# A change to a kernel

A Trainium2 kernel in Tile for eight cores. Each change is traced through the code before it is run; then its result is given, and at the end why.

## The inputs

From the reference program:

~~~python
D_MODEL = 2048
BATCH = 1
SEQ = 512
DEPTH = 1
ATT_HEADS = 8
ATT_HEAD_DIM = 128
ATT_WIDTH = ATT_HEADS * ATT_HEAD_DIM
DILATION_PATTERNS = ((128, 1), (512, 4), (2048, 16))
BLOCK = 128
MLSTM_HEADS = 4
MLSTM_HEAD_DIM = 256
MLSTM_WIDTH = MLSTM_HEADS * MLSTM_HEAD_DIM
MLSTM_CHUNK = 64
CONV_WIDTH = 4
NORM_EPS = 1e-6
IN_SPLITS = (ATT_WIDTH,) * 4 + (MLSTM_WIDTH,) * 5 + (2 * MLSTM_HEADS, D_MODEL, D_MODEL)
IN_COLS = sum(IN_SPLITS)
kernel_name = 'hybrid_dilated_attn_mlstm_block'
_drawn_inputs = setup_float32
def setup_float32(seed: int = 0) -> dict:
    key = jax.random.key(0)
    ks = jax.random.split(key, 16)
    nrm = jax.random.normal
    f32 = jnp.float32
    x = nrm(ks[0], (BATCH, SEQ, D_MODEL), f32)
    c = nrm(ks[1], (BATCH, D_MODEL), f32)
    norm_gain = 1.0 + 0.02 * nrm(ks[2], (DEPTH, D_MODEL), f32)
    w_ada = nrm(ks[3], (DEPTH, D_MODEL, 3 * D_MODEL), f32) * (0.5 * D_MODEL ** -0.5)
    b_ada = 0.02 * nrm(ks[4], (DEPTH, 3 * D_MODEL), f32)
    w_in = nrm(ks[5], (DEPTH, D_MODEL, IN_COLS), f32) * (D_MODEL ** -0.5)
    b_i = 0.1 * nrm(ks[6], (DEPTH, MLSTM_HEADS), f32)
    b_f = jnp.linspace(3.0, 6.0, MLSTM_HEADS, dtype=f32)[None] + 0.1 * nrm(ks[7], (DEPTH, MLSTM_HEADS), f32)
    b_gate_if = jnp.concatenate([b_i, b_f], axis=-1)
    conv_w = nrm(ks[8], (DEPTH, CONV_WIDTH, 2 * MLSTM_WIDTH), f32) * (CONV_WIDTH ** -0.5)
    conv_b = 0.02 * nrm(ks[9], (DEPTH, 2 * MLSTM_WIDTH), f32)
    mlstm_norm_gain = 1.0 + 0.02 * nrm(ks[10], (DEPTH, MLSTM_WIDTH), f32)
    w_proj_attn = nrm(ks[11], (DEPTH, ATT_WIDTH, D_MODEL), f32) * (ATT_WIDTH ** -0.5)
    w_proj_mlstm = nrm(ks[12], (DEPTH, MLSTM_WIDTH, D_MODEL), f32) * (MLSTM_WIDTH ** -0.5)
    w_out = nrm(ks[13], (DEPTH, D_MODEL, D_MODEL), f32) * (D_MODEL ** -0.5)
    final_gain = 1.0 + 0.02 * nrm(ks[14], (D_MODEL,), f32)
    return {'x': x, 'c': c, 'norm_gain': norm_gain, 'w_ada': w_ada, 'b_ada': b_ada, 'w_in': w_in,
            'b_gate_if': b_gate_if, 'conv_w': conv_w, 'conv_b': conv_b,
            'mlstm_norm_gain': mlstm_norm_gain, 'w_proj_attn': w_proj_attn,
            'w_proj_mlstm': w_proj_mlstm, 'w_out': w_out, 'final_gain': final_gain}
def setup_float32(seed=0):
    import zlib
    import numpy as np
    out = dict(_drawn_inputs(seed))
    spreads = {}
    factors = {'norm_gain': 8.0,
     'b_ada': 3.777,
     'conv_b': 200.0,
     'mlstm_norm_gain': 105.792,
     'final_gain': 19.955}
    for name, (base, spread) in spreads.items():
        noise = np.random.default_rng([zlib.crc32(name.encode()), seed]).standard_normal(out[name].shape)
        drawn = base * np.exp(spread * noise) if base else spread * noise
        out[name] = __import__('jax').numpy.asarray(drawn.astype(out[name].dtype))
    for name, factor in factors.items():
        out[name] = (out[name] * factor).astype(out[name].dtype)
    return out
def setup_inputs():
    return {k: jnp.asarray(v).astype(jnp.bfloat16) for k, v in setup_float32(0).items()}
~~~

## The kernel

This version passes the check below.

~~~python
import numpy as np
import concourse.bass as bass
from concourse import mybir
BF = mybir.dt.bfloat16
F32 = mybir.dt.float32
ACT = mybir.ActivationFunctionType
ALU = mybir.AluOpType
AX = mybir.AxisListType
GROUPS = [list(range(8))]
EPS = 1e-6
def input_shard_spec():
    return {}
def kernel(tc, ins, outs):
    nc = tc.nc
    import ml_dtypes
    ident_np = np.eye(128, dtype=np.float32)
    c_i = np.arange(512)[None, :]
    p_i = np.arange(128)[:, None]
    delta = 384 + p_i - c_i
    cnt = ((delta >= 0) & (delta <= 128)).astype(np.float32)
    cnt += ((delta >= 0) & (delta % 4 == 0)).astype(np.float32)
    cnt += ((delta >= 0) & (delta % 16 == 0)).astype(np.float32)
    lcnt = np.where(cnt > 0, np.log(np.maximum(cnt, 1.0)), -1e30).astype(np.float32)
    slopes = 2.0 ** (-np.arange(1, 9, dtype=np.float32))
    slopes_np = -np.broadcast_to(slopes.reshape(4, 1, 2), (4, 128, 2)).astype(np.float32)
    tri_np = (p_i <= np.arange(128)[None, :]).astype(ml_dtypes.bfloat16)
    c_identb = nc.inline_tensor(ident_np.astype(ml_dtypes.bfloat16), name="c_identb")
    c_identf = nc.inline_tensor(ident_np, name="c_identf")
    c_delta = nc.inline_tensor(delta.astype(np.float32), name="c_delta")
    c_lcnt = nc.inline_tensor(lcnt, name="c_lcnt")
    c_slope = nc.inline_tensor(np.ascontiguousarray(slopes_np), name="c_slope")
    c_tri = nc.inline_tensor(tri_np, name="c_tri")
    x, cvec, w_ada, w_in = ins["x"], ins["c"], ins["w_ada"], ins["w_in"]
    import contextlib
    st = contextlib.ExitStack()
    with st:
        cp = st.enter_context(tc.sbuf_pool(name="const", bufs=1))
        wp = st.enter_context(tc.sbuf_pool(name="wring", bufs=14))
        RS = [128, 16, 264]
        wk = st.enter_context(tc.sbuf_pool(name="work", bufs=2))
        ps = st.enter_context(tc.psum_pool(name="ps", bufs=5))
        pa = st.enter_context(tc.psum_pool(name="pa", bufs=3))
        big = []
        def load(out, in_, depth=3):
            d = nc.sync.dma_start(out=out, in_=in_)
            if len(big) >= depth:
                tc.add_manual_dep(
                    d.ins, big[-depth].ins.name,
                    mybir.DependencyInfo(mybir.DependencyClass.Sync, mybir.DependencyReason.DATA),
                    reason="queue depth")
            big.append(d)
            return d
        def small(out, in_):
            return nc.scalar.dma_start(out=out, in_=in_)
        ct = cp.tile([128, 16], BF, name="ct")
        identb = cp.tile([128, 128], BF, name="identb")
        prow = cp.tile([80, 128], BF, name="prow")
        wa_view = w_ada[0].rearrange("(p k) c -> p k c", p=128)
        xt, wa = [], []
        ET = mybir.EngineType
        def load_x(i):
            if i % 2 == 0:
                xh = wp.tile(RS, BF, name=f"xh{i}", tag="w")
                load_x.cur = xh[:].rearrange("p a b -> p (a b)")[:, 0:4096].rearrange("p (a b) -> p a b", a=2)
            load(load_x.cur[:, i % 2, :], x[0][i * 128:(i + 1) * 128, :], depth=3)
            xt.append(load_x.cur[:, i % 2, :])
        with tc.manual_schedule(engines={ET.SP, ET.Activation}):
            for i in range(3):
                load_x(i)
            small(identb[:], c_identb[:, :])
            small(ct[:], cvec[0].rearrange("(p k) -> p k", p=128))
            small(prow[0:16, :], ins["norm_gain"][0].rearrange("(a b) -> a b", b=128))
            small(prow[16:64, :], ins["b_ada"][0].rearrange("(a b) -> a b", b=128))
            small(prow[64:80, :], ins["final_gain"].rearrange("(a b) -> a b", b=128))
            pid = nc.partition_id()
            pair = nc.s_assert_within(pid >> 1, 0, 3)
            role = nc.s_assert_within(pid & 1, 0, 1)
            for i in range(2):
                t = wp.tile(RS, BF, name=f"wa{i}", tag="w")
                for hh in range(2):
                    load(t[:, hh * 8:(hh + 1) * 8, 0:256],
                         wa_view[:, hh * 8:(hh + 1) * 8, bass.ds(pid * 256 + i * 2048, 256)])
                wa.append(t)
            load_x(3)
        crow = cp.tile([6, 512], BF, name="crow")
        nc.gpsimd.memset(crow[:], 0.0)
        bif = cp.tile([128, 8], BF, name="bif")
        identf = cp.tile([128, 128], F32, name="identf")
        slope = cp.tile([128, 2], F32, name="slope")
        tri = cp.tile([128, 128], BF, name="tri")
        def mids():
            nc.sync.dma_start(out=slope[:], in_=c_slope[bass.ds(pair, 1), :, :].rearrange("a p c -> (a p) c"))
            for qk in range(2):
                nc.sync.dma_start(out=crow[0:4, qk * 256:(qk + 1) * 256],
                                  in_=ins["conv_w"][0][:, bass.ds(pair * 256 + qk * 1024, 256)])
                nc.sync.dma_start(out=crow[4:5, qk * 256:(qk + 1) * 256],
                                  in_=ins["conv_b"][:, bass.ds(pair * 256 + qk * 1024, 256)])
            nc.sync.dma_start(out=crow[5:6, 0:256], in_=ins["mlstm_norm_gain"][:, bass.ds(pair * 256, 256)])
            nc.sync.dma_start(out=bif[:], in_=ins["b_gate_if"][0:1, :].partition_broadcast(128))
            nc.sync.dma_start(out=tri[:], in_=c_tri[:, :])
            nc.sync.dma_start(out=identf[:], in_=c_identf[:, :])
        wv = w_in[0].rearrange("(kt p) c -> p kt c", p=128)
        offs = [pair * 256 + role * 4096,
                pair * 256 + 1024 + role * 4096,
                pair * 256 + 2048 + role * 4096,
                pair * 256 + 3072 + role * 4096,
                (pair * 512 + 9224) * (1 - role) + (pair * 256 + 8192) * role,
                (pair * 512 + 9480) * (1 - role) + (pair * 512 + 11528) * role,
                pair * 512 + 11272]
        offs[4] = pair * 512 + 9224 - role * (pair * 256 + 1032)
        offs[5] = pair * 512 + 9480 + role * 2048
        offs = [nc.s_assert_within(o, 0, 13320 - 256) for o in offs]
        pieces = []
        for j in range(7):
            t = wp.tile(RS, BF, name=f"win{j}", tag="w")
            if j == 1:
                mids()
            if j == 2:
                nc.sync.dma_start(out=t[:, :, 256:264], in_=wv[:, :, 9216:9224])
            n = 4 if j == 0 else 2
            for hh in range(n):
                load(t[:, hh * 16 // n:(hh + 1) * 16 // n, 0:256],
                     wv[:, hh * 16 // n:(hh + 1) * 16 // n, bass.ds(offs[j], 256)])
            pieces.append(t)
        wag = wp.tile(RS, BF, name="wag", tag="w")
        for hh in range(2):
            load(wag[:, hh * 8:(hh + 1) * 8, 0:256], wa_view[:, hh * 8:(hh + 1) * 8, bass.ds(pid * 256 + 4096, 256)])
        xmy = wk.tile([64, 2048], BF, name="xmy", tag="y", bufs=3)
        load(xmy[:], x[0][bass.ds(pid * 64, 64), :])
        wpa = ins["w_proj_attn"][0].rearrange("(kt p) c -> p kt c", p=128)
        wpm = ins["w_proj_mlstm"][0].rearrange("(kt p) c -> p kt c", p=128)
        wo = ins["w_out"][0].rearrange("(kt p) c -> p kt c", p=128)
        wproj, wout = [], []
        for j in range(8):
            t = wp.tile(RS, BF, name=f"wpr{j}", tag="w")
            load(t[:, 0:8, 0:256], wpa[:, :, j * 256:(j + 1) * 256])
            load(t[:, 8:16, 0:256], wpm[:, :, j * 256:(j + 1) * 256])
            wproj.append(t)
        for j in range(8):
            t = wp.tile(RS, BF, name=f"wou{j}", tag="w")
            for hh in range(2):
                load(t[:, hh * 8:(hh + 1) * 8, 0:256], wo[:, hh * 8:(hh + 1) * 8, j * 256:(j + 1) * 256])
            wout.append(t)
        ET = mybir.EngineType
        hT = cp.tile([128, 16, 512], BF, name="hT", tag="hT")
        ss = cp.tile([128, 8], F32, name="ss")
        rstd = cp.tile([128, 4], F32, name="rstd")
        neghalf = cp.tile([128, 4], F32, name="neghalf")
        pcol = cp.tile([128, 80], F32, name="pcol")
        b1 = cp.tile([128, 16], F32, name="b1")
        modsh = cp.tile([128, 4], F32, name="modsh")
        modall = cp.tile([128, 8, 4], F32, name="modall")
        modA = cp.tile([128, 16], F32, name="modA")
        modS = cp.tile([128, 16], F32, name="modS")
        junk = cp.tile([128, 1], F32, name="junk")
        ys, mss = [], []
        def sq(i, n):
            y = wk.tile([128, 2048], BF, name="y", tag="y", bufs=3)
            ms = wk.tile([128, 1], F32, name="ms", tag="ms", bufs=4)
            nc.scalar.activation(out=y[:, 0:n], in_=xt[i][:, 0:n], func=ACT.Square, accum_out=ss[:, i:i + 1])
            nc.vector.scalar_tensor_tensor(out=y[:, n:2048], in0=xt[i][:, n:2048], scalar=1.0,
                                           in1=xt[i][:, n:2048], op0=ALU.mult, op1=ALU.mult, accum_out=ss[:, 4 + i:5 + i])
            ys.append(y)
            mss.append(ms)
        def msq(i):
            ms = mss[i]
            nc.vector.tensor_tensor(out=ms[:], in0=ss[:, i:i + 1], in1=ss[:, 4 + i:5 + i], op=ALU.add)
            nc.vector.tensor_scalar(out=ms[:], in0=ms[:], scalar1=1.0 / 2048, scalar2=EPS,
                                    op0=ALU.mult, op1=ALU.add)
            nc.gpsimd.tensor_tensor(out=rstd[:, i:i + 1], in0=ms[:], in1=neghalf[:, 0:1], op=ALU.pow)
        def yy(i, n):
            nc.vector.tensor_scalar(out=ys[i][:, 0:n], in0=xt[i][:, 0:n], scalar1=rstd[:, i:i + 1], scalar2=None, op0=ALU.mult)
            if n < 2048:
                nc.scalar.activation(out=ys[i][:, n:2048], in_=xt[i][:, n:2048], func=ACT.Copy, scale=rstd[:, i:i + 1])
        tps = {}
        def tr(i):
            for g in range(4):
                tp = ps.tile([128, 4, 128], BF, name="tp", tag="mm")
                tps[(i, g)] = tp
                for k in range(4):
                    kt = g * 4 + k
                    nc.tensor.transpose(tp[:, k, :], ys[i][:, kt * 128:(kt + 1) * 128], identb[:])
        def ev(i):
            for g in range(4):
                dst = hT[:, g * 4:(g + 1) * 4, i * 128:(i + 1) * 128]
                if g % 2 == 0:
                    nc.vector.tensor_copy(dst, tps[(i, g)][:])
                else:
                    nc.scalar.copy(dst, tps[(i, g)][:])
        with tc.manual_schedule(engines={ET.PE, ET.Activation, ET.DVE, ET.Pool}):
            nc.gpsimd.memset(neghalf[:], -0.5)
            nc.scalar.activation(out=junk[:], in_=neghalf[:, 0:1], func=ACT.Tanh)
            sq(0, 1024)
            msq(0)
            sq(1, 1408)
            yy(0, 2048)
            tr(0)
            msq(1)
            ev(0)
            yy(1, 2048)
            sq(2, 1408)
            tr(1)
            msq(2)
            ev(1)
            yy(2, 2048)
            tr(2)
            pcol_ps = pa.tile([128, 80], BF, name="pcol_ps", tag="pa")
            nc.tensor.transpose(pcol_ps[:], prow[:], identb[0:80, 0:80])
            ev(2)
            nc.vector.tensor_copy(pcol[:], pcol_ps[:])
            nc.vector.tensor_scalar(out=b1[:], in0=pcol[:, 32:48], scalar1=1.0, scalar2=None, op0=ALU.add)
            mod_ps = pa.tile([128, 4], F32, name="mod_ps", tag="pa")
            for i in range(2):
                for m in range(2):
                    for k in range(16):
                        nc.tensor.matmul(mod_ps[:, i * 2 + m:i * 2 + m + 1], lhsT=wa[i][:, k, m * 128:(m + 1) * 128],
                                         rhs=ct[:, k:k + 1], start=(k == 0), stop=(k == 15))
            nc.vector.tensor_copy(modsh[:], mod_ps[:])
            with tc.collective(replica_groups=GROUPS, shared_outs=[modall[:]], sems=1) as cc:
                (r,) = cc.sems
                inc = cc.remote_dma_broadcast_einops(modall[:], modsh[:], remote_sem=r, repeat="R p f -> S p R f")
                sq(3, 1024)
                msq(3)
                yy(3, 1536)
                tr(3)
                ev(3)
                cc.wait_inc(r, inc, acquire=[modall[:]])
            nc.vector.tensor_tensor(out=modA[:].rearrange("p (r j) -> p r j", j=2), in0=modall[:, :, 2:4],
                                    in1=b1[:].rearrange("p (r j) -> p r j", j=2), op=ALU.add)
            nc.vector.tensor_tensor(out=modA[:], in0=modA[:], in1=pcol[:, 0:16], op=ALU.mult)
            nc.vector.tensor_tensor(out=modS[:].rearrange("p (r j) -> p r j", j=2), in0=modall[:, :, 0:2],
                                    in1=pcol[:, 16:32].rearrange("p (r j) -> p r j", j=2), op=ALU.add)
            for kt in range(16):
                if kt % 3 != 2:
                    nc.vector.tensor_scalar(out=hT[:, kt, :], in0=hT[:, kt, :], scalar1=modA[:, kt:kt + 1],
                                            scalar2=modS[:, kt:kt + 1], op0=ALU.mult, op1=ALU.add)
                else:
                    nc.scalar.activation(out=hT[:, kt, :], in_=hT[:, kt, :], func=ACT.Identity, scale=modA[:, kt:kt + 1],
                                         bias=modS[:, kt:kt + 1])
            ccol_ps = pa.tile([128, 4, 6], BF, name="ccol_ps", tag="pa")
            for i in range(4):
                nc.tensor.transpose(ccol_ps[:, i, :], crow[:, i * 128:(i + 1) * 128], identb[0:6, 0:6])
            ccol = cp.tile([128, 4, 6], F32, name="ccol")
            nc.vector.tensor_copy(ccol[:], ccol_ps[:])
        def projT(piece, c0):
            p = ps.tile([128, 512], F32, name="pj", tag="mm")
            for k in range(16):
                nc.tensor.matmul(p[:], lhsT=piece[:, k, c0:c0 + 128], rhs=hT[:, k, :], start=(k == 0), stop=(k == 15))
            return p
        def projN(piece, tt, n):
            p = ps.tile([128, n], F32, name="pn", tag="mm")
            for k in range(16):
                nc.tensor.matmul(p[:], lhsT=hT[:, k, tt * 128:(tt + 1) * 128], rhs=piece[:, k, 0:n],
                                 start=(k == 0), stop=(k == 15))
            return p
        u = cp.tile([128, 8, 2, 64], BF, name="u")
        gsh = cp.tile([128, 8, 6, 64], BF, name="gsh")
        def gate_tiles(lst):
            for slot, (pc, c0) in enumerate(lst):
                p = projT(pieces[pc], c0)
                nc.scalar.activation(out=gsh[:, :, slot, :], in_=p[:].rearrange("p (s t) -> p s t", t=64),
                                     func=ACT.Tanh, scale=0.5)
        with tc.If(role == 0) as cmp:
            with tc.sbuf_pool(name="attn", bufs=1) as ap, tc.sbuf_pool(name="attn2", bufs=2) as ap2:
                lcnt_t = ap.tile([128, 512], F32, name="lcnt")
                delta_t = ap.tile([128, 512], F32, name="delta")
                small(delta_t[:], c_delta[:, :])
                small(lcnt_t[:], c_lcnt[:, :])
                bias = []
                for h in range(2):
                    b = ap.tile([128, 512], F32, name=f"bias{h}")
                    nc.vector.scalar_tensor_tensor(out=b[:], in0=delta_t[:], scalar=slope[:, h:h + 1], in1=lcnt_t[:],
                                                   op0=ALU.mult, op1=ALU.add)
                    bias.append(b)
                qT, kT, sz = [], [], []
                for h in range(2):
                    t = ap.tile([128, 512], BF, name=f"qT{h}")
                    nc.scalar.copy(t[:], projT(pieces[0], h * 128)[:])
                    qT.append(t)
                for h in range(2):
                    t = ap.tile([128, 512], BF, name=f"kT{h}")
                    nc.scalar.copy(t[:], projT(pieces[1], h * 128)[:])
                    kT.append(t)
                vt = ap.tile([128, 4, 256], BF, name="vt")
                for tt in range(4):
                    nc.scalar.copy(vt[:, tt, :], projN(pieces[2], tt, 256)[:])
                PT = []
                for h in range(2):
                    pt = ap.tile([128, 4, 512], BF, name=f"PT{h}")
                    PT.append(pt)
                    for tt in range(4):
                        n = (tt + 1) * 128
                        sp = pa.tile([128, n], F32, name="sp", tag="pa")
                        nc.tensor.matmul(sp[:], lhsT=qT[h][:, tt * 128:(tt + 1) * 128], rhs=kT[h][:, 0:n],
                                         start=True, stop=True)
                        sm = ap2.tile([128, n], F32, name="sm", tag="sm")
                        nc.vector.scalar_tensor_tensor(out=sm[:], in0=sp[:], scalar=128.0 ** -0.5,
                                                       in1=bias[h][:, 512 - n:512], op0=ALU.mult, op1=ALU.add)
                        nm = ap2.tile([128, 1], F32, name="nm", tag="nm")
                        nc.vector.tensor_reduce(out=nm[:], in_=sm[:], axis=AX.X, op=ALU.max, negate=True)
                        pr = ap2.tile([128, n], BF, name="pr", tag="pr")
                        den = ap2.tile([128, 1], F32, name="den", tag="den")
                        nc.scalar.activation(out=pr[:], in_=sm[:], func=ACT.Exp, bias=nm[:], accum_out=den[:])
                        rd = ap2.tile([128, 1], F32, name="rd", tag="rd")
                        nc.vector.reciprocal(rd[:], den[:])
                        pn = ap2.tile([128, n], BF, name="pn2", tag="pn2")
                        nc.vector.tensor_scalar(out=pn[:], in0=pr[:], scalar1=rd[:], scalar2=0.5,
                                                op0=ALU.mult, op1=ALU.mult)
                        tp = pa.tile([128, tt + 1, 128], BF, name="ptp", tag="pa")
                        for s in range(tt + 1):
                            nc.tensor.transpose(tp[:, s, :], pn[:, s * 128:(s + 1) * 128], identb[:])
                        nc.vector.tensor_copy(pt[:, 0:tt + 1, tt * 128:(tt + 1) * 128], tp[:])
                for h in range(2):
                    p = projT(pieces[3], h * 128)
                    th = ap.tile([128, 512], BF, name=f"th{h}")
                    nc.scalar.activation(out=th[:], in_=p[:], func=ACT.Tanh, scale=0.5)
                    s = ap.tile([128, 512], BF, name=f"sz{h}")
                    nc.vector.scalar_tensor_tensor(out=s[:], in0=th[:], scalar=1.0, in1=p[:], op0=ALU.add, op1=ALU.mult)
                    sz.append(s)
                for h in range(2):
                    op = pa.tile([128, 512], F32, name="op", tag="pa")
                    for s in range(4):
                        nc.tensor.matmul(op[:, s * 128:512], lhsT=vt[:, s, h * 128:(h + 1) * 128],
                                         rhs=PT[h][:, s, s * 128:512], start=(s == 0), stop=(s == 3))
                    nc.vector.tensor_tensor(out=u[:, :, h, :], in0=op[:].rearrange("p (s t) -> p s t", t=64),
                                            in1=sz[h][:].rearrange("p (s t) -> p s t", t=64), op=ALU.mult)
                gate_tiles([(4, 0), (4, 128), (5, 0), (5, 128), (6, 0), (6, 128)])
        with cmp.Else():
            with tc.sbuf_pool(name="ml", bufs=1) as mp, tc.sbuf_pool(name="ml2", bufs=2) as mp2:
                nc.gpsimd.memset(gsh[:, :, 2:6, :], 0.0)
                hg = mp.tile([128, 2], F32, name="hg")
                nc.vector.tensor_scalar(out=hg[:].rearrange("p (a b) -> p a b", b=1), in0=ccol[:, 0:2, 5:6], scalar1=0.5,
                                        scalar2=None, op0=ALU.mult)
                ones1 = mp.tile([1, 128], F32, name="ones1")
                nc.gpsimd.memset(ones1[:], 1.0)
                onesr = mp.tile([1, 512], F32, name="onesr")
                nc.gpsimd.memset(onesr[:], 1.0)
                va = mp.tile([128, 4, 257], BF, name="va")
                nc.gpsimd.memset(va[:, :, 256:257], 1.0)
                qk = []
                def conv(i):
                    p = projT(pieces[i // 2], (i % 2) * 128)
                    acc = mp2.tile([128, 512], F32, name="acc", tag="acc")
                    nc.scalar.activation(out=acc[:], in_=p[:], func=ACT.Identity, scale=ccol[:, i, 3:4], bias=ccol[:, i, 4:5])
                    for d in range(1, 4):
                        nc.vector.scalar_tensor_tensor(out=acc[:, d:], in0=p[:, 0:512 - d], scalar=ccol[:, i, 3 - d:4 - d],
                                                       in1=acc[:, d:], op0=ALU.mult, op1=ALU.add)
                    th = mp2.tile([128, 512], BF, name="cth", tag="cth")
                    nc.scalar.activation(out=th[:], in_=acc[:], func=ACT.Tanh, scale=0.5)
                    t = mp.tile([128, 512], BF, name=f"qk{i}")
                    nc.vector.scalar_tensor_tensor(out=t[:], in0=th[:], scalar=1.0, in1=acc[:], op0=ALU.add, op1=ALU.mult)
                    qk.append(t)
                for i in range(4):
                    conv(i)
                ifs = mp.tile([128, 4, 8], F32, name="ifs")
                for tt in range(4):
                    p = projN(pieces[2], tt, 264)
                    nc.scalar.copy(va[:, tt, 0:256], p[:, 0:256])
                    nc.vector.tensor_tensor(out=ifs[:, tt, :], in0=p[:, 256:264], in1=bif[:], op=ALU.add)
                ig = mp.tile([128, 4], F32, name="ig")
                fg = mp.tile([128, 4], F32, name="fg")
                nc.vector.tensor_copy(ig[:].rearrange("p (a b) -> p a b", b=1), ifs[:, :, bass.ds(pair, 1)])
                nc.vector.tensor_copy(fg[:].rearrange("p (a b) -> p a b", b=1), ifs[:, :, bass.ds(pair + 4, 1)])
                ab = mp.tile([128, 4], F32, name="ab")
                nc.vector.scalar_tensor_tensor(out=ab[:], in0=fg[:], scalar=-1.0, in1=fg[:], op0=ALU.mult, op1=ALU.max)
                nc.scalar.activation(out=ab[:], in_=ab[:], func=ACT.Exp, scale=-1.0)
                nc.vector.tensor_scalar(out=ab[:], in0=ab[:], scalar1=1.0, scalar2=None, op0=ALU.add)
                nc.scalar.activation(out=ab[:], in_=ab[:], func=ACT.Ln)
                lf = mp.tile([128, 4], F32, name="lf")
                nc.vector.scalar_tensor_tensor(out=lf[:], in0=fg[:], scalar=0.0, in1=ab[:], op0=ALU.min, op1=ALU.subtract)
                to = mp.tile([128, 4, 256], BF, name="to")
                def oproj(tt):
                    p = projN(pieces[3], tt, 256)
                    nc.scalar.activation(out=to[:, tt, :], in_=p[:], func=ACT.Tanh, scale=0.5)
                lfr = pa.tile([1, 512], F32, name="lfr", tag="pa")
                igr = pa.tile([1, 512], F32, name="igr", tag="pa")
                for tt in range(4):
                    nc.tensor.transpose(lfr[:, tt * 128:(tt + 1) * 128], lf[:, tt:tt + 1], identf[:])
                for tt in range(4):
                    nc.tensor.transpose(igr[:, tt * 128:(tt + 1) * 128], ig[:, tt:tt + 1], identf[:])
                Br = mp.tile([1, 512], F32, name="Br")
                nc.vector.tensor_tensor_scan(Br[:], onesr[:], lfr[:], 0.0, ALU.mult, ALU.add)
                ar = mp.tile([1, 512], F32, name="ar")
                nc.vector.tensor_tensor(out=ar[:], in0=igr[:], in1=Br[:], op=ALU.subtract)
                nMr = mp.tile([1, 512], F32, name="nMr")
                nc.vector.tensor_tensor_scan(nMr[:], ar[:], ar[:], 0.0, ALU.max, ALU.max)
                nc.vector.tensor_scalar(out=nMr[:], in0=nMr[:], scalar1=-1.0, scalar2=None, op0=ALU.mult)
                er = Br
                nc.vector.tensor_tensor(out=er[:], in0=nMr[:], in1=Br[:], op=ALU.subtract)
                nc.scalar.activation(out=er[:], in_=er[:], func=ACT.Exp)
                nMp = pa.tile([128, 512], F32, name="nMp", tag="pa")
                nc.tensor.matmul(nMp[:], lhsT=ones1[:], rhs=nMr[:], start=True, stop=True)
                nMb = mp.tile([128, 512], F32, name="nMb")
                nc.scalar.copy(nMb[:], nMp[:])
                colp = pa.tile([128, 8], F32, name="colp", tag="pa")
                for tt in range(4):
                    nc.tensor.transpose(colp[:, tt:tt + 1], ar[:, tt * 128:(tt + 1) * 128], identf[0:1, 0:1])
                for tt in range(4):
                    nc.tensor.transpose(colp[:, 4 + tt:5 + tt], er[:, tt * 128:(tt + 1) * 128], identf[0:1, 0:1])
                col = mp.tile([128, 8], F32, name="col")
                nc.vector.tensor_copy(col[:, 0:4], colp[:, 0:4])
                nc.vector.tensor_scalar(out=col[:, 4:8], in0=colp[:, 4:8], scalar1=2.0, scalar2=None, op0=ALU.mult)
                for tt in range(4):
                    oproj(tt)
                W = []
                for s in range(4):
                    n = 512 - s * 128
                    dm = mp2.tile([128, n], F32, name="dm", tag="dm")
                    nc.vector.tensor_scalar(out=dm[:], in0=nMb[:, s * 128:512], scalar1=col[:, s:s + 1], scalar2=0.0,
                                            op0=ALU.add, op1=ALU.min)
                    D = mp2.tile([128, n], BF, name="D", tag="D")
                    nc.scalar.activation(out=D[:], in_=dm[:], func=ACT.Exp)
                    nc.vector.tensor_tensor(out=D[:, 0:128], in0=D[:, 0:128], in1=tri[:], op=ALU.mult)
                    sp = pa.tile([128, n], F32, name="sp2", tag="pa")
                    for e in range(2):
                        nc.tensor.matmul(sp[:], lhsT=qk[2 + e][:, s * 128:(s + 1) * 128], rhs=qk[e][:, s * 128:512],
                                         start=(e == 0), stop=(e == 1))
                    w = mp.tile([128, n], BF, name=f"W{s}")
                    nc.vector.scalar_tensor_tensor(out=w[:], in0=sp[:], scalar=1.0 / 64, in1=D[:], op0=ALU.mult, op1=ALU.mult)
                    W.append(w)
                r2 = mp.tile([128, 4], F32, name="r2")
                g = mp.tile([128, 4, 256], F32, name="g")
                bs = mp.tile([128, 4, 6], F32, name="bs")
                mv = mp.tile([128, 4, 2], F32, name="mv")
                for tt in range(4):
                    nump = pa.tile([128, 257], F32, name="nump", tag="pa")
                    for s in range(tt + 1):
                        nc.tensor.matmul(nump[:], lhsT=W[s][:, (tt - s) * 128:(tt - s + 1) * 128], rhs=va[:, s, :],
                                         start=(s == 0), stop=(s == tt))
                    nc.scalar.activation(out=r2[:, tt:tt + 1], in_=nump[:, 256:257], func=ACT.Abs, scale=2.0)
                    nc.vector.scalar_tensor_tensor(out=g[:, tt, :], in0=to[:, tt, :], scalar=1.0, in1=nump[:, 0:256],
                                                   op0=ALU.add, op1=ALU.mult)
                    nc.vector.bn_stats(bs[:, tt, :], g[:, tt, :])
                    nc.vector.bn_aggr(mv[:, tt, :], bs[:, tt, :])
                rv = mp.tile([128, 4], F32, name="rv")
                nc.vector.tensor_tensor(out=rv[:], in0=r2[:], in1=col[:, 4:8], op=ALU.max)
                nc.vector.reciprocal(rv[:], rv[:])
                t1 = mp.tile([128, 4], F32, name="t1")
                nc.vector.tensor_tensor(out=t1[:].rearrange("p (a b) -> p a b", b=1), in0=mv[:, :, 1:2],
                                        in1=rv[:].rearrange("p (a b) -> p a b", b=1), op=ALU.mult)
                nc.vector.tensor_tensor(out=t1[:], in0=t1[:], in1=rv[:], op=ALU.mult)
                nc.vector.tensor_scalar(out=t1[:], in0=t1[:], scalar1=EPS, scalar2=None, op0=ALU.add)
                nc.gpsimd.tensor_tensor(out=t1[:], in0=t1[:], in1=neghalf[:], op=ALU.pow)
                nc.vector.tensor_tensor(out=t1[:], in0=t1[:], in1=rv[:], op=ALU.mult)
                hz = mp.tile([128, 4, 256], BF, name="hz")
                for tt in range(4):
                    p = projN(pieces[4], tt, 256)
                    th = mp2.tile([128, 256], BF, name="zth", tag="zth")
                    nc.scalar.activation(out=th[:], in_=p[:], func=ACT.Tanh, scale=0.5)
                    sz = mp2.tile([128, 256], BF, name="szm", tag="szm")
                    nc.vector.scalar_tensor_tensor(out=sz[:], in0=th[:], scalar=1.0, in1=p[:], op0=ALU.add, op1=ALU.mult)
                    hn = mp2.tile([128, 256], BF, name="hn", tag="hn")
                    nc.vector.tensor_scalar(out=hn[:], in0=g[:, tt, :], scalar1=mv[:, tt, 0:1], scalar2=t1[:, tt:tt + 1],
                                            op0=ALU.subtract, op1=ALU.mult)
                    nc.vector.tensor_tensor(out=hz[:, tt, :], in0=hn[:], in1=sz[:], op=ALU.mult)
                for c in range(2):
                    tp = pa.tile([128, 512], BF, name="utp", tag="pa")
                    for tt in range(4):
                        nc.tensor.transpose(tp[:, tt * 128:(tt + 1) * 128], hz[:, tt, c * 128:(c + 1) * 128], identb[:])
                    nc.vector.tensor_scalar(out=u[:, :, c, :], in0=tp[:].rearrange("p (s t) -> p s t", t=64),
                                            scalar1=hg[:, c:c + 1], scalar2=None, op0=ALU.mult)
                gate_tiles([(5, 0), (5, 128)])
        uall = cp.tile([128, 8, 2, 64], BF, name="uall")
        with tc.collective(replica_groups=GROUPS, shared_outs=[uall[:]], sems=1) as cc:
            (r,) = cc.sems
            inc = cc.remote_dma_broadcast_einops(uall[:].rearrange("p r c t -> p r (c t)"),
                                                 u[:].rearrange("p s c t -> p s (c t)"),
                                                 remote_sem=r, rearrange="R p S f -> S p R f")
            cc.wait_inc(r, inc, acquire=[uall[:]])
        gall = cp.tile([128, 8, 6, 64], BF, name="gall")
        with tc.collective(replica_groups=GROUPS, shared_outs=[gall[:]], sems=1) as cc:
            (r,) = cc.sems
            inc = cc.remote_dma_broadcast_einops(gall[:].rearrange("p r c t -> p r (c t)"),
                                                 gsh[:].rearrange("p s c t -> p s (c t)"),
                                                 remote_sem=r, rearrange="R p S f -> S p R f")
            cc.wait_inc(r, inc, acquire=[gall[:]])
        mg_ps = pa.tile([128, 2], F32, name="mg_ps", tag="pa")
        for m in range(2):
            for k in range(16):
                nc.tensor.matmul(mg_ps[:, m:m + 1], lhsT=wag[:, k, m * 128:(m + 1) * 128], rhs=ct[:, k:k + 1],
                                 start=(k == 0), stop=(k == 15))
        mgsh = cp.tile([128, 2], F32, name="mgsh")
        nc.vector.tensor_copy(mgsh[:], mg_ps[:])
        xTm = cp.tile([128, 16, 64], BF, name="xTm")
        for g in range(2):
            tp = pa.tile([128, 8, 64], BF, name="xtp", tag="pa")
            for k in range(8):
                kt = g * 8 + k
                nc.tensor.transpose(tp[:, k, :], xmy[:, kt * 128:(kt + 1) * 128], identb[0:64, 0:64])
            nc.vector.tensor_copy(xTm[:, g * 8:(g + 1) * 8, :], tp[:])
        mgall = cp.tile([128, 8, 2], F32, name="mgall")
        with tc.collective(replica_groups=GROUPS, shared_outs=[mgall[:]], sems=1) as cc:
            (r,) = cc.sems
            inc = cc.remote_dma_broadcast_einops(mgall[:], mgsh[:], remote_sem=r, repeat="R p f -> S p R f")
            cc.wait_inc(r, inc, acquire=[mgall[:]])
        gcol = cp.tile([128, 16], F32, name="gcol")
        nc.vector.tensor_tensor(out=gcol[:].rearrange("p (r j) -> p r j", j=2), in0=mgall[:],
                                in1=pcol[:, 48:64].rearrange("p (r j) -> p r j", j=2), op=ALU.add)
        nc.vector.tensor_scalar(out=gcol[:], in0=gcol[:], scalar1=0.5, scalar2=None, op0=ALU.mult)
        late_t = wp.tile(RS, BF, name="late", tag="w")
        late = late_t[:].rearrange("p a b -> p (a b)")[:, 0:4096].rearrange("p (a b) -> p a b", b=1024)
        mT = late[:, 0, :].rearrange("p (a b) -> p a b", b=64)
        for q in range(4):
            ya = ps.tile([128, 4, 64], F32, name="ya", tag="mm")
            yb = ps.tile([128, 4, 64], F32, name="yb", tag="mm")
            for which, yp in ((0, ya), (1, yb)):
                for d in range(4):
                    dt = q * 4 + d
                    w = wproj[dt // 2]
                    c0 = (dt % 2) * 128
                    for k in range(8):
                        nc.tensor.matmul(yp[:, d, :], lhsT=w[:, which * 8 + k, c0:c0 + 128],
                                         rhs=uall[:, 2 * (k // 2) + which, k % 2, :], start=(k == 0), stop=(k == 7))
            gf = gall[:].rearrange("p r c t -> p (r c t)")
            mm = wk.tile([128, 3, 256], F32, name="mm3", tag="y", bufs=3)
            nc.vector.scalar_tensor_tensor(out=mm[:, 0, :], in0=gf[:, q * 768:q * 768 + 256], scalar=1.0,
                                           in1=ya[:].rearrange("p a b -> p (a b)"), op0=ALU.add, op1=ALU.mult)
            nc.vector.scalar_tensor_tensor(out=mm[:, 1, :], in0=gf[:, q * 768 + 256:q * 768 + 512], scalar=1.0,
                                           in1=yb[:].rearrange("p a b -> p (a b)"), op0=ALU.add, op1=ALU.mult)
            m1 = mm[:, 0, :].rearrange("p (a b) -> p a b", b=64)
            m2 = mm[:, 1, :].rearrange("p (a b) -> p a b", b=64)
            nc.vector.tensor_tensor(out=mT[:, q * 4:(q + 1) * 4, :], in0=m1, in1=m2, op=ALU.add)
        onec = cp.tile([128, 1], BF, name="onec")
        nc.vector.memset(onec[:], 1.0)
        ssp = pa.tile([128, 1], F32, name="ssp", tag="pa")
        wf = late[:, 1, :].rearrange("p (a b) -> p a b", b=64)
        sq = late[:, 2, :].rearrange("p (a b) -> p a b", b=64)
        for q in range(4):
            op = ps.tile([128, 4, 64], F32, name="opj", tag="mm")
            for d in range(4):
                dt = q * 4 + d
                w = wout[dt // 2]
                c0 = (dt % 2) * 128
                for k in range(16):
                    nc.tensor.matmul(op[:, d, :], lhsT=w[:, k, c0:c0 + 128], rhs=mT[:, k, :], start=(k == 0), stop=(k == 15))
            rr = wk.tile([128, 4, 64], F32, name="rr", tag="y", bufs=3)
            nc.vector.tensor_tensor(out=rr[:], in0=op[:], in1=gcol[:, q * 4:(q + 1) * 4].broadcast_to([128, 4, 64]) if False else gcol[:, q * 4:(q + 1) * 4].unsqueeze(2).to_broadcast([128, 4, 64]), op=ALU.mult)
            nc.vector.tensor_tensor(out=rr[:], in0=rr[:], in1=xTm[:, q * 4:(q + 1) * 4, :], op=ALU.add)
            nc.scalar.activation(out=sq[:, q * 4:(q + 1) * 4, :], in_=rr[:], func=ACT.Square)
            nc.vector.tensor_tensor(out=wf[:, q * 4:(q + 1) * 4, :], in0=rr[:], in1=pcol[:, 64 + q * 4:64 + (q + 1) * 4].unsqueeze(2).to_broadcast([128, 4, 64]), op=ALU.mult)
        for half in range(2):
            for dt in range(16):
                nc.tensor.matmul(ssp[half * 64:(half + 1) * 64, :], lhsT=sq[:, dt, :], rhs=onec[:], start=(dt == 0), stop=(dt == 15))
        rs = cp.tile([128, 1], F32, name="rs")
        nc.vector.tensor_scalar(out=rs[:], in0=ssp[:], scalar1=1.0 / 2048, scalar2=EPS, op0=ALU.mult, op1=ALU.add)
        nc.gpsimd.tensor_tensor(out=rs[:], in0=rs[:], in1=neghalf[:, 0:1], op=ALU.pow)
        fin = late[:, 3, :]
        for g in range(2):
            tp = ps.tile([128, 4, 128], BF, name="ftp", tag="mm")
            for half in range(2):
                for k in range(4):
                    dt = half * 8 + g * 4 + k
                    nc.tensor.transpose(tp[half * 64:(half + 1) * 64, k, :], wf[:, dt, :], identb[:])
            if g == 0:
                nc.vector.tensor_scalar(out=fin[:, 0:512], in0=tp[:].rearrange("p a b -> p (a b)"), scalar1=rs[:], scalar2=None, op0=ALU.mult)
            else:
                nc.scalar.activation(out=fin[:, 512:1024], in_=tp[:].rearrange("p a b -> p (a b)"), func=ACT.Copy, scale=rs[:])
        every = cp.tile([128, 8, 1024], BF, name="every", tag="hT")
        with tc.collective(replica_groups=GROUPS, shared_outs=[every[:]], sems=1) as cc:
            (r,) = cc.sems
            inc = cc.remote_dma_broadcast_einops(every[:], fin, remote_sem=r, repeat="R p f -> S p R f")
            cc.wait_inc(r, inc, acquire=[every[:]])
        ov = outs[0][0].rearrange("(r t) (h f) -> h t r f", t=64, h=2)
        nc.sync.dma_start(out=ov[0], in_=every[0:64, :, :])
        nc.scalar.dma_start(out=ov[1], in_=every[64:128, :, :])
~~~

## The check

Each version is built for the chip and then run in the instruction-level simulator with its race detector on. The run must end, and the outputs must be finite and agree with the reference within bounds. A version can fail by a data race, a semaphore race, a deadlock, NaN or inf, wrong values, a read of memory that it has not written, or a refusal by the build. The simulator fills memory that was never written with NaN and refuses most reads of bytes that still belong to an earlier tile. Tile gives a tile its slot at its first write; tiles of one tag take their slots in the order in which the code first writes them, while other ready work may be reordered; a deadlock over slots is found when the kernel is built.

## Change 1, to the kernel above

~~~diff
--- before.py
+++ after.py
@@ -26,7 +26,6 @@
     tri_np = (p_i <= np.arange(128)[None, :]).astype(ml_dtypes.bfloat16)
     c_identb = nc.inline_tensor(ident_np.astype(ml_dtypes.bfloat16), name="c_identb")
     c_identf = nc.inline_tensor(ident_np, name="c_identf")
-    c_delta = nc.inline_tensor(delta.astype(np.float32), name="c_delta")
     c_lcnt = nc.inline_tensor(lcnt, name="c_lcnt")
     c_slope = nc.inline_tensor(np.ascontiguousarray(slopes_np), name="c_slope")
     c_tri = nc.inline_tensor(tri_np, name="c_tri")
@@ -88,6 +87,7 @@
         identf = cp.tile([128, 128], F32, name="identf")
         slope = cp.tile([128, 2], F32, name="slope")
         tri = cp.tile([128, 128], BF, name="tri")
+        lcnt_t = wk.tile([128, 512], F32, name="lcnt", tag="y", bufs=3)
         def mids():
             nc.sync.dma_start(out=slope[:], in_=c_slope[bass.ds(pair, 1), :, :].rearrange("a p c -> (a p) c"))
             for qk in range(2):
@@ -99,6 +99,7 @@
             nc.sync.dma_start(out=bif[:], in_=ins["b_gate_if"][0:1, :].partition_broadcast(128))
             nc.sync.dma_start(out=tri[:], in_=c_tri[:, :])
             nc.sync.dma_start(out=identf[:], in_=c_identf[:, :])
+            nc.sync.dma_start(out=lcnt_t[:], in_=c_lcnt[:, :])
         wv = w_in[0].rearrange("(kt p) c -> p kt c", p=128)
         offs = [pair * 256 + role * 4096,
                 pair * 256 + 1024 + role * 4096,
@@ -111,17 +112,18 @@
         offs[5] = pair * 512 + 9480 + role * 2048
         offs = [nc.s_assert_within(o, 0, 13320 - 256) for o in offs]
         pieces = []
-        for j in range(7):
-            t = wp.tile(RS, BF, name=f"win{j}", tag="w")
-            if j == 1:
-                mids()
-            if j == 2:
-                nc.sync.dma_start(out=t[:, :, 256:264], in_=wv[:, :, 9216:9224])
-            n = 4 if j == 0 else 2
-            for hh in range(n):
-                load(t[:, hh * 16 // n:(hh + 1) * 16 // n, 0:256],
-                     wv[:, hh * 16 // n:(hh + 1) * 16 // n, bass.ds(offs[j], 256)])
-            pieces.append(t)
+        with tc.manual_schedule(engines={ET.SP}):
+            for j in range(7):
+                t = wp.tile(RS, BF, name=f"win{j}", tag="w")
+                if j == 1:
+                    mids()
+                if j == 2:
+                    nc.sync.dma_start(out=t[:, :, 256:264], in_=wv[:, :, 9216:9224])
+                n = 4 if j == 0 else 2
+                for hh in range(n):
+                    load(t[:, hh * 16 // n:(hh + 1) * 16 // n, 0:256],
+                         wv[:, hh * 16 // n:(hh + 1) * 16 // n, bass.ds(offs[j], 256)])
+                pieces.append(t)
         wag = wp.tile(RS, BF, name="wag", tag="w")
         for hh in range(2):
             load(wag[:, hh * 8:(hh + 1) * 8, 0:256], wa_view[:, hh * 8:(hh + 1) * 8, bass.ds(pid * 256 + 4096, 256)])
@@ -202,24 +204,29 @@
             tr(1)
             msq(2)
             ev(1)
+            mod_ps = pa.tile([128, 4], F32, name="mod_ps", tag="pa")
+            def gemv(i):
+                for m in range(2):
+                    for k in range(16):
+                        nc.tensor.matmul(mod_ps[:, i * 2 + m:i * 2 + m + 1], lhsT=wa[i][:, k, m * 128:(m + 1) * 128],
+                                         rhs=ct[:, k:k + 1], start=(k == 0), stop=(k == 15))
+            gemv(0)
             yy(2, 2048)
             tr(2)
+            gemv(1)
             pcol_ps = pa.tile([128, 80], BF, name="pcol_ps", tag="pa")
             nc.tensor.transpose(pcol_ps[:], prow[:], identb[0:80, 0:80])
             ev(2)
             nc.vector.tensor_copy(pcol[:], pcol_ps[:])
             nc.vector.tensor_scalar(out=b1[:], in0=pcol[:, 32:48], scalar1=1.0, scalar2=None, op0=ALU.add)
-            mod_ps = pa.tile([128, 4], F32, name="mod_ps", tag="pa")
-            for i in range(2):
-                for m in range(2):
-                    for k in range(16):
-                        nc.tensor.matmul(mod_ps[:, i * 2 + m:i * 2 + m + 1], lhsT=wa[i][:, k, m * 128:(m + 1) * 128],
-                                         rhs=ct[:, k:k + 1], start=(k == 0), stop=(k == 15))
             nc.vector.tensor_copy(modsh[:], mod_ps[:])
             with tc.collective(replica_groups=GROUPS, shared_outs=[modall[:]], sems=1) as cc:
                 (r,) = cc.sems
                 inc = cc.remote_dma_broadcast_einops(modall[:], modsh[:], remote_sem=r, repeat="R p f -> S p R f")
                 sq(3, 1024)
+                warm_ps = pa.tile([128, 512], F32, name="warm_ps", tag="pa")
+                for _ in range(5):
+                    nc.tensor.matmul(warm_ps[:], lhsT=identb[:], rhs=xt[0][:, 0:512], start=True, stop=True)
                 msq(3)
                 yy(3, 1536)
                 tr(3)
@@ -262,10 +269,9 @@
                                      func=ACT.Tanh, scale=0.5)
         with tc.If(role == 0) as cmp:
             with tc.sbuf_pool(name="attn", bufs=1) as ap, tc.sbuf_pool(name="attn2", bufs=2) as ap2:
-                lcnt_t = ap.tile([128, 512], F32, name="lcnt")
                 delta_t = ap.tile([128, 512], F32, name="delta")
-                small(delta_t[:], c_delta[:, :])
-                small(lcnt_t[:], c_lcnt[:, :])
+                nc.gpsimd.iota(delta_t[:], [[-1, 512]], base=384, channel_multiplier=1,
+                               allow_small_or_imprecise_dtypes=True)
                 bias = []
                 for h in range(2):
                     b = ap.tile([128, 512], F32, name=f"bias{h}")
~~~

### Trace

1. Hunks in order.
   - (a) The `c_delta` constant is dropped.
   - (b) `lcnt_t` is now a `[128, 512]` F32 tile of pool `wk`, `tag="y", bufs=3`.
   - (c) `mids()` gains a sync DMA into `lcnt_t`.
   - (d) The `win` loop, with `mids()` inside it, is placed under `manual_schedule(engines={ET.SP})`.
   - (e) `mod_ps` is created earlier and its matmuls are split into `gemv(0)` and `gemv(1)` around `tr(2)`.
   - (f) Five matmuls into `warm_ps` (pool `pa`) are added inside the first collective.
   - (g) In the role-0 branch, two small DMAs and the local `lcnt_t` go, and `delta_t` is filled by a GpSimd `iota`.

2. Hunks (a) and (g), values. `delta` was `384 + p_i - c_i`. The iota has base 384, channel multiplier 1 and pattern `[[-1, 512]]`, so element (p, c) is 384 + p - c. At (0, 0) it is 384, at (0, 511) it is -127, and at (127, 0) it is 511. All are small integers, exact in F32. The output is SBUF, which GpSimd may write, and the Trainium skill lists `iota` as work for GpSimd. The only reader of `delta_t` is the `bias` instruction on VectorE, which Tile orders after the write. No name still uses `c_delta`. This place holds.

3. Hunk (e), the accumulation groups. Each column of `mod_ps` is a start/stop group of 16 matmuls, run to its end before the next column starts. Between `gemv(0)` and `gemv(1)` stand `yy(2)` and the transposes of `tr(2)`, which write `tp` tiles of pool `ps`, in other banks. Does the `start` of column 2 harm columns 0 and 1? The Trainium skill's PSUM page says that a first matmul clears bits over the bank and leaves the data, and no later matmul adds to columns 0 or 1. The read is `tensor_copy(modsh[:], mod_ps[:])`, after all four columns are written.

4. Hunk (e), operands. `gemv(0)` reads `wa[0]` and `ct`, loaded on the SP and ACT queues in the first manual block, before anything that depends on PE. `gemv` is defined after `wa` is filled. PE waits for those DMAs and nothing in them waits for PE.

5. Hunk (f), slots of `pa` (3). First writes run `mod_ps` (1), `pcol_ps` (2), `warm_ps` (3), then `ccol_ps`, which needs a release. `mod_ps` is released after the `modsh` copy, which precedes it on DVE. `warm_ps` is one bank, 512 F32 = 2048 bytes, and each matmul is its own start/stop pair. `xt[0]` and `identb` are both BF and already loaded. The extra read keeps the `xh0` slot of tag `w` longer. That tag holds `xh0`, `xh2`, `wa0`, `wa1`, seven `win`, `wag`, `wpr0` and `wpr1`, 14 in all, so `wpr2` is the first tile that waits for a release, and the warm matmuls do not depend on `wpr2`. This closes.

6. Hunk (d), order on SP. The block fixes the code order of the SP instructions. The `load` dependency points at `big[-3]`, always an earlier DMA. `mids()` writes `crow` rows after the Pool `memset(crow[:], 0.0)`, which waits for nothing. The `win` tiles take slots 5 to 11 of 14, so none of these DMAs waits for a slot. No cycle arises on this queue by itself.

7. Hunks (b) and (c), slots of tag `y`. In the code's order of first writes, the tag now carries: `lcnt_t` (in `mids()`, at j = 1), `xmy` (`load(xmy[:], ...)` after `wag`), y0, y1, y2, y3, four `mm3`, four `rr`. Bytes per partition: `lcnt_t` 2048, `xmy` and each y 4096, `mm3` 3072, so the slot size does not change. There are three slots.
   - `lcnt_t` takes one. Its last reader is the `bias` instruction in `tc.If(role == 0)`, long after the norm.
   - `xmy` takes one. Its last reader is the `xtp` transpose after the gate collective.
   - y0 takes the third, at `sq(0, 1024)`.

8. Question: where does y1 get a slot? It is first written in `sq(1, 1408)`, by the ACT `Square` and the DVE `scalar_tensor_tensor`. The free ones could come from `lcnt_t`, `xmy` or y0. The first two are released only after the If and later, and those need `hT`, which needs all four y tiles. That leaves y0.

9. When is y0 released? After `tr(0)` on PE, which reads `ys[0]`, itself written by `yy(0, 2048)`, a VectorE `tensor_scalar`. The code in the manual block reads `sq(0, 1024)`, `msq(0)`, `sq(1, 1408)`, `yy(0, 2048)`, `tr(0)`, with DVE, ACT and PE all named in `engines`. On DVE the sequence is therefore: sq0's product, two of `msq(0)`, sq1's product into y1, then `yy(0)`. The sq1 product cannot start before y1 has a slot; `yy(0)` stands behind it on the strictly FIFO VectorE queue; `tr(0)` needs `yy(0)`; y0's slot needs `tr(0)`. The loop is closed.

10. Can anything break the loop? If `xmy` were first written after y1, then `lcnt_t`, y0 and y1 would fit, but tiles of one tag are first written in code order, and `load(xmy[:], ...)` stands before `sq(0, 1024)`. Reordering `yy(0)` ahead of `sq(1)` is excluded by the manual schedule. For comparison, the earlier kernel had `xmy`, y0, y1 in the three slots; y2 at `sq(2, 1408)` came after `tr(0)` and `yy(1)` in the order, and y3 after `tr(1)`, so it advanced. The one permanent occupant added makes the difference.

11. Weighing. The iota, the split `gemv`, the warm matmuls and the SP order all close. The slot cycle of tag `y` follows from the code order and does not depend on timing; it is met when the schedule is built, before any value is computed. The forecast is a deadlock over slots, with y1 waiting for y0's slot while y0's transposes wait behind y1's first write.

Verdict before the run: it deadlocks (chance of passing: 4 in 100).

### Result

The version deadlocked.

~~~text
concourse.bass_interp.DeadlockException: Deadlock detected!
Tile y_265 (needed by I-267, InstActivation from kernel.py::162) is waiting for a slot of tag 'y' (without tag= or offset=, a tile's tag is its name) of pool 'work' (bufs=3); all of that tag's slots are held by lcnt_152, xmy_193, y_258.
Tile wpr2_201 (needed by I-202, InstDMACopy from kernel.py::44) is waiting for a slot of tag 'w' of pool 'wring' (bufs=14); all of that tag's slots are held by wa0_138, wa1_141, wag_190, win0_155, win1_160, win2_173, win3_177, win4_180, win5_183, win6_186, wpr0_195, wpr1_198, xh0_114, xh2_117.
If the tiles on a line above must be live at the same time, raise bufs= for their tag or give some of them another tag.
Core 0, ins I-205, InstDMACopy from kernel.py::44 deadlocked waiting for instruction I-202, InstDMACopy from kernel.py::44 to start in instruction I-205
Core 0, ins I-206, InstDMACopy from kernel.py::44 deadlocked waiting for instruction I-202, InstDMACopy from kernel.py::44 to complete in instruction I-206
Core 0, ins I-214, InstDMACopy from kernel.py::44 deadlocked waiting for instruction I-211, InstDMACopy from kernels/tile_own_71
~~~

## Trying a fix

Step 9 found this loop: `y_265` waits at I-267, the ACT `Square` of y1, while `lcnt_152`, `xmy_193` and `y_258` hold the 3 slots. Hunk (b) set it off. `lcnt_t` needs other space; its 2048 bytes match the later-written `xTm`, so sharing that slot adds none.

~~~diff
--- before.py
+++ after.py
@@ -88,5 +88,5 @@
         slope = cp.tile([128, 2], F32, name="slope")
         tri = cp.tile([128, 128], BF, name="tri")
-        lcnt_t = wk.tile([128, 512], F32, name="lcnt", tag="y", bufs=3)
+        lcnt_t = cp.tile([128, 512], F32, name="lcnt", tag="xTm")
         def mids():
             nc.sync.dma_start(out=slope[:], in_=c_slope[bass.ds(pair, 1), :, :].rearrange("a p c -> (a p) c"))
@@ -488,5 +488,5 @@
         mgsh = cp.tile([128, 2], F32, name="mgsh")
         nc.vector.tensor_copy(mgsh[:], mg_ps[:])
-        xTm = cp.tile([128, 16, 64], BF, name="xTm")
+        xTm = cp.tile([128, 16, 64], BF, name="xTm", tag="xTm")
         for g in range(2):
             tp = pa.tile([128, 8, 64], BF, name="xtp", tag="pa")
~~~

Tag `y` again starts with `xmy`, y0 and y1, and y2 follows y0's transposes. The shared slot holds `lcnt_t` until the branch is over; `xTm` is first written after the branch and nothing in the branch waits for it. Both tiles take 2048 bytes, so pool `const` keeps its size. The remaining risk is a second fault hidden behind the deadlock, in the SP order, the early `mod_ps`, the warm matmuls or the iota. Chance of passing: 88 in 100.

The patched version passed the check.

The run confirms that moving `lcnt_t` out of tag `y` clears the deadlock and that no second fault lay behind it for this check; the patched version was not run on a chip. The patch cures the fault and keeps every hunk's aim. It adds only a wait of `xTm`'s first write for the last read of `lcnt_t`, and that write already came later, since the `xtp` tiles it copies take slots of tag `pa` behind the branch's tiles. No run tested the iota, the split `gemv`, the warm matmuls or the SP order alone.

## Why change 1 failed

The deciding rule comes from the slot rules stated under the check: tiles of one tag are first written in code order, and each needs a free slot at its first write. What protected these lines before the change was that only `xmy` stayed long in tag `y`. Two slots then alternated among the y tiles, and each later y stood after the transposes that freed an earlier one.

The `wpr2` line is likely a consequence: each holder of a `w` slot still has a reader behind y1's first write, some inside the norm, such as `gemv(0)` for `wa0` and `sq(2, 1408)` for `xh2`.

On a chip. The build stops while the instructions are being ordered, so no program exists and nothing reaches a chip.

The trace in hindsight. Steps 7 to 9 decided it, and they hold. Step 5's count of 14 `w` tiles, with `wpr2` the first to wait, matches the message's list. Step 8's words that the later readers "need `hT`" hold only indirectly for both tiles. The `bias` instruction reads `delta_t`, `slope` and `lcnt_t`, not `hT`; it is held because it stands in the If, which is scheduled as one unit after the norm and whose projections read `hT`. The `xtp` transposes read `xmy` and `identb`, and wait behind earlier tiles of tag `pa`. The patched version, which differs only in the pool, tag and `bufs` of `lcnt` and in the tag written out for `xTm`, shows that the iota, the split `gemv`, the warm matmuls and the SP order pass this check together. The trace named no second fault.

To carry over. When a tile that lives long is added to a ring tag, count the slots that stay held at each later first write, and check that the release which must free a slot does not itself wait for the write that needs it, whether through data, through other slots or through the order that a manual schedule fixes.
